# A change to a kernel

A Trainium2 kernel in raw Bass. Each change is traced through the code before it is run; then its result is given, and at the end why.

## The inputs

From the reference program:

~~~python
D_MODEL = 1024
BATCH = 1
SEQ = 256
DEPTH = 1
HEAD_DIM = 128
H_DELTA = D_MODEL // HEAD_DIM
DK_DELTA = HEAD_DIM
DV_DELTA = HEAD_DIM
CONV_WIDTH = 4
CHUNK = 64
H_DIFF = D_MODEL // HEAD_DIM
DH_DIFF = HEAD_DIM // 2
DV_DIFF = HEAD_DIM
Q_BLOCK = 128
N_BUCKETS = 32
MAX_DISTANCE = 128
N_EXPERTS = 32
TOP_K = 4
D_FF = D_MODEL
SWIGLU_LIMIT = 7.0
SWIGLU_ALPHA = 1.702
EXPERT_BLOCK = 256
EPS = 1e-6
W_DELTA_QK = H_DELTA * DK_DELTA
W_DELTA_V = H_DELTA * DV_DELTA
W_DIFF_QK = H_DIFF * 2 * DH_DIFF
W_DIFF_V = H_DIFF * DV_DIFF
CONV_CH = 2 * W_DELTA_QK + W_DELTA_V
IN_SPLITS = (W_DELTA_QK, W_DELTA_QK, W_DELTA_V, W_DELTA_V, H_DELTA, H_DELTA,
             W_DIFF_QK, W_DIFF_QK, W_DIFF_V, D_MODEL, D_MODEL)
D_IN = sum(IN_SPLITS)
kernel_name = 'hybrid_gdn_diffattn_moe_block'
_drawn_inputs = setup_inputs
def setup_inputs(seed: int = 0) -> dict:
    key = jax.random.key(seed)
    ks = jax.random.split(key, 24)
    def nrm(k, shape, scale):
        return scale * jax.random.normal(k, shape, jnp.float32)
    dt = jnp.exp(jax.random.uniform(ks[5], (DEPTH, H_DELTA), jnp.float32, math.log(1e-3), math.log(1e-1)))
    return {
        'x': nrm(ks[0], (BATCH, SEQ, D_MODEL), 1.0),
        'g_mix': 1.0 + nrm(ks[1], (DEPTH, D_MODEL), 0.02),
        'w_in': nrm(ks[2], (DEPTH, D_MODEL, D_IN), D_MODEL ** -0.5),
        'b_gate': nrm(ks[3], (DEPTH, 2, D_MODEL), 0.1),
        'conv_w': nrm(ks[4], (DEPTH, CONV_WIDTH, CONV_CH), CONV_WIDTH ** -0.5),
        'a_log': jnp.log(jax.random.uniform(ks[6], (DEPTH, H_DELTA), jnp.float32, 1.0, 16.0)),
        'dt_bias': dt + jnp.log(-jnp.expm1(-dt)),
        'g_delta_out': 1.0 + nrm(ks[7], (DEPTH, DV_DELTA), 0.02),
        'q_norm': 1.0 + nrm(ks[8], (DEPTH, DH_DIFF), 0.02),
        'k_norm': 1.0 + nrm(ks[9], (DEPTH, DH_DIFF), 0.02),
        'lambda_q1': nrm(ks[10], (DEPTH, DH_DIFF), 0.1),
        'lambda_k1': nrm(ks[11], (DEPTH, DH_DIFF), 0.1),
        'lambda_q2': nrm(ks[12], (DEPTH, DH_DIFF), 0.1),
        'lambda_k2': nrm(ks[13], (DEPTH, DH_DIFF), 0.1),
        'g_subln': 1.0 + nrm(ks[14], (DEPTH, DV_DIFF), 0.02),
        'rel_bias': nrm(ks[15], (N_BUCKETS, H_DIFF), 0.5),
        'w_o': nrm(ks[16], (DEPTH, D_MODEL, D_MODEL), D_MODEL ** -0.5),
        'g_ffn': 1.0 + nrm(ks[17], (DEPTH, D_MODEL), 0.02),
        'w_router': nrm(ks[18], (DEPTH, D_MODEL, N_EXPERTS), D_MODEL ** -0.5),
        'b_router': nrm(ks[19], (DEPTH, N_EXPERTS), 0.01),
        'w_up': nrm(ks[20], (DEPTH, N_EXPERTS, D_MODEL, 2 * D_FF), D_MODEL ** -0.5),
        'b_up': nrm(ks[21], (DEPTH, N_EXPERTS, 2 * D_FF), 0.02),
        'w_down': nrm(ks[22], (DEPTH, N_EXPERTS, D_FF, D_MODEL), D_FF ** -0.5),
        'b_down': nrm(ks[23], (DEPTH, N_EXPERTS, D_MODEL), 0.02),
    }
def setup_inputs(seed=0):
    import zlib
    import numpy as np
    out = dict(_drawn_inputs(seed))
    spreads = {}
    factors = {'lambda_q1': 5.385, 'b_up': 5.65, 'b_down': 6.483, 'g_delta_out': 3.145}
    for name, (base, spread) in spreads.items():
        noise = np.random.default_rng([zlib.crc32(name.encode()), seed]).standard_normal(out[name].shape)
        drawn = base * np.exp(spread * noise) if base else spread * noise
        out[name] = __import__('jax').numpy.asarray(drawn.astype(out[name].dtype))
    for name, factor in factors.items():
        out[name] = (out[name] * factor).astype(out[name].dtype)
    return out
~~~

## The kernel

This version passes the check below. Parts that the changes do not touch are left out, as marked.

~~~python
import math
from contextlib import ExitStack
import concourse.bass as bass
import numpy as np
from concourse import mybir
F32 = mybir.dt.float32
BF16 = mybir.dt.bfloat16
I32 = mybir.dt.int32
U32 = mybir.dt.uint32
ALU = mybir.AluOpType
ACT = mybir.ActivationFunctionType
AX_X = mybir.AxisListType.X
P = 128
EPS = 1e-6
LAM_INIT = 0.8 - 0.6 * math.exp(-0.3 * 0)
LIMIT = 7.0
ALPHA = 1.702
MAX_DISTANCE = 128
TOP_K = 4
SLOTS = 64
FUTURE = -1e30
def bucket_ranges(n_buckets, seq):
    exact = n_buckets // 2
    n = np.arange(seq)
    nf = np.maximum(n, 1).astype(np.float32)
    far = exact + (np.log(nf / exact) / math.log(MAX_DISTANCE / exact) * (n_buckets - exact)).astype(np.int32)
    b = np.where(n < exact, n, np.minimum(far, n_buckets - 1))
    return [(int(n[b == i].min()), int(n[b == i].max())) for i in range(n_buckets)]
def block_kernel(nc, x, g_mix, w_in, b_gate, conv_w, a_log, dt_bias, g_delta_out, q_norm, k_norm,
                 lambda_q1, lambda_k1, lambda_q2, lambda_k2, g_subln, rel_bias, w_o, g_ffn,
                 w_router, b_router, w_up, b_up, w_down, b_down, out):
    _, T, D = x.shape
    NB = T // P
    KC = D // P
    H = D // P
    E = w_router.shape[2]
    F = w_down.shape[2]
    NBUCK = rel_bias.shape[0]
    assert NB == 2 and KC == 8 and F == D and E == 32
    C_Q, C_K, C_V, C_Z, C_BA = 0, D, 2 * D, 3 * D, 4 * D
    C_QD = 4 * D + 2 * H
    C_KD, C_VD, C_GA, C_GB = C_QD + D, C_QD + 2 * D, C_QD + 3 * D, C_QD + 4 * D
    GROUPS = [C_K, C_Q, C_V, C_QD, C_KD, C_VD, C_Z, C_GA, C_GB]
    NPIECE = 2 * len(GROUPS)
    QD, KD, VD, Z, GA, GB = range(6)
    def w_place(n):
        return (8, 9, 6)[n % 3]
    NSLOT = 11
    PERIOD = 12
    TWICE = 5
    EARLY = {14: (0,), 15: (1,), 16: (2,), 17: (3, 4)}
    NEARLY = 5
    SLABS = 6 * E
    def slab_order():
        order = list(range(NSLOT))
        for s in range(NSLOT, SLABS, 6):
            behind = 5 if s < 48 else 3 if s < 66 else 1 if s < 90 else 0
            order += [s]
            order += range(s + 1, min(s + 6, SLABS))
            order.remove(s)
            order.insert(min(order.index(s + 1) + behind, len(order)) if s + 1 < SLABS else len(order), s)
        return order
    def occupant_before(s):
        return s - 6 if s % 6 == TWICE else s - PERIOD
    SLAB_ORDER = slab_order()
    assert sorted(SLAB_ORDER) == list(range(SLABS))
    COPIES = 32
    WARM = 20
    UP_ORDER = [(c, n) for c in range(6) for n in range(2)] + [(c, n) for n in range(2) for c in (6, 7)]
# ... lines 70 to 74 left out
    after = {}
    def put(i, *its):
        after.setdefault(i, []).extend(its)
# ... lines 78 to 104 left out
        put(22 + 2 * h, ("aw", h))
        put(23 + 2 * h, ("a2", h))
        put(24 + 2 * h, ("a3", h))
    for i in after:
        after[i].sort(key=lambda it: {"aw": 0, "a2": 0, "a1": 2}.get(it[0], 1))
    put(46, ("mt", 0), ("mt", 1))
    put(39, ("odn",))
    put(41, ("oan",))
    sched = []
    extra = {2: [("ba",)], 4: [("gc",)], 5: [("gr",)], 8: [("E",)], 12: [("nr", 0)], 19: [("kq", 0, 0)], 20: [("kq", 0, 1)],
             21: [("kq", 1, 0)], 22: [("kq", 1, 1)]}
    for t in range(24):
        sched.append(("tile", t))
        if 4 <= t < 20:
            sched.append(("nsum", t - 4))
        sched += extra.get(t, [])
    for i in range(48):
        sched.append(("pj", i // 2, i % 2))
        sched += after.get(i, [])
    USES_A = {"kq", "kt", "vt", "n2", "y1", "y2", "y3", "yt", "s1", "o0", "ks", "qs", "o1"}
    nA = {it: i for i, it in enumerate([it for it in sched if it[0] in USES_A])}
    nB = {it: i for i, it in enumerate([it for it in sched if it[0] in ("qt", "ktd")])}
    ROOTS = ["x", "k", "qd", "kd", "oa", "od", "r0", "r1"]
    ctx = ExitStack()
    with ctx:
        ctx.enter_context(nc.allow_non_contiguous_dma(reason="small parameter vectors"))
        def sb(name, shape, dt=F32):
            return ctx.enter_context(nc.sbuf_tensor(name, shape, dt))
        def sem(name):
            return ctx.enter_context(nc.semaphore(name))
        ring = sb("ring", [P, NSLOT, 4 * D])
        xt = sb("xt", [P, NB, D])
        hT = ring[:, 10, 0:2 * D].rearrange("p (c t) -> p c t", c=KC)
        buf_c = ring[:, 10, 2 * D:4 * D]
        buf_a = sb("buf_a", [P, 2 * D])
        buf_b = sb("buf_b", [P, 2 * D])
        consts = sb("consts", [P, 5, P])
        plan = sb("plan", [P, 768])
        ident, tri, negm, gdor, gsubr = (consts[:, i, :] for i in range(5))
        bup3 = sb("bup3", [96, 2 * D], BF16)
        wrt = sb("wrt", [P, KC, E])
        brow = sb("brow", [P, E])
        tri_b = sb("tri_b", [P, P], BF16)
        ones_b = sb("ones_b", [P, P], BF16)
        iota_s = sb("iota_s", [P, P])
        iota_e = sb("iota_e", [P, E])
        seleye = sb("seleye", [96, 160], BF16)
        selE = sb("selE", [96, SLOTS], BF16)
        ones = sb("ones", [P, 1])
        par = sb("par", [P, 112])
        wba = sb("wba", [P, KC, 2 * H])
        sm = sb("sm", [P, 600])
        nr_i = sb("nr_i", [1, 2], I32)
        def heads_of(ap):
            return ap.rearrange("p (b h j) -> p b h j", b=NB, h=H)
        kqT = ring[:, 0, :].rearrange("p (h b s j) -> p h b s j", h=H, b=NB, s=2)
        Vp = heads_of(ring[:, 1, 0:2 * D])
        EP = heads_of(ring[:, 1, 2 * D:])
# ... lines 163 to 178 left out
        sqb = ring[:, 4, 2304:3328].rearrange("p (i t) -> p i t", i=4)
        atq = ring[:, 4, 0:2 * D].rearrange("p (h t) -> p h t", h=H)
        atk = ring[:, 4, 2 * D:].rearrange("p (h t) -> p h t", h=H)
        NBU = 2 * D // 4
# ... lines 183 to 190 left out
        aT = [ring[:, 5, 2304 + 384 * i:2304 + 384 * (i + 1)].rearrange("p (k q) -> p k q", k=3) for i in range(2)]
        tmpg = [ring[:, 5, 3 * D + 512 * i:3 * D + 512 * (i + 1)] for i in range(2)]
        junk = ring[:, 7, 2 * D:3 * D]
        gbias = ring[:, 7, 0:2 * D].rearrange("p (g d) -> p g d", g=2)
        xn = buf_a[:, :].rearrange("p (b d) -> p b d", b=NB)
        qdt = xn
        OD = xn
        kdt = buf_b[:, :].rearrange("p (b d) -> p b d", b=NB)
        OA = kdt
        OA_h = heads_of(buf_b[:, :])
        OD_h = heads_of(buf_a[:, :])
        gz = buf_c[:, :].rearrange("p (b d) -> p b d", b=NB)
        gz_h = heads_of(buf_c[:, :])
        sq_c = gz
        mixT = hT
        pb = ctx.enter_context(nc.psum_tensor("pb", [P, 8, 512], F32))
        psA = pb[:, 2:4, :].rearrange("p b (h j) -> p (b h) j", h=4)
        psA2 = pb[:, 2:4, :].rearrange("p b (h s j) -> p (b h) s j", h=2, s=2)
        psA_f = pb[:, 2:4, :].rearrange("p b j -> p (b j)")
        psB = pb[:, 4:6, :].rearrange("p b (h j) -> p (b h) j", h=4)
        psG = pb[:, 2:6, :].rearrange("p b (h j) -> p (b h) j", h=4)
        r_dram = nc.dram_tensor("t5_rows", [8, COPIES, 384], F32)
        m_dram = nc.dram_tensor("m_blocks", [64, 1024], F32)
        t_dram = nc.dram_tensor("t_blocks", [64, 1024], F32)
        at = [0]
        def small(n=16):
            at[0] += n
            return sm[:, at[0] - n:at[0]]
        def small_bh():
            return small(16).rearrange("p (b h) -> p b h", b=2)
        ba_a, beta, t1, t2, gg, gc, egc, bhat, kinv, qeps, so, rsd, odss, oss = (small_bh() for _ in range(14))
        kx, kw, ow, ox = (small_bh() for _ in range(4))
# ... lines 223 to 240 left out
        GT = moe2[:, 1536:1792]
# ... lines 242 to 269 left out
        s_sq, s_nmm = sem("norm_squares_ready"), sem("norm_sums_done")
        s_bap, s_bact, s_bdve = sem("beta_a_projected"), sem("beta_a_act_steps"), sem("beta_a_dve_steps")
        s_ug, s_gcp, s_gc, s_grow = sem("g_ready"), sem("gc_summed"), sem("gc_ready"), sem("gc_rows_turned")
        s_kdd, s_kda, s_dif, s_dex = sem("kdec_difference"), sem("kdec_ready"), sem("decay_difference"), sem("decay_ready")
        s_psA, s_psAf = sem("psA_steps_done"), sem("psA_steps_taken")
        s_psB, s_psBf = sem("psB_steps_done"), sem("psB_steps_taken")
        s_mst, s_m32, s_tc, s_tst = sem("m_stored"), sem("m_blocks_loaded"), sem("inverse_blocks_ready"), sem("inverse_stored")
        s_t0 = [sem(f"inverse_loaded_{b}") for b in range(NB)]
        s_tc0 = sem("inverse_blocks_started")
        s_t0z, s_off, s_s0 = sem("t0_zeroed"), sem("m_diagonal_cleared"), sem("s0_ready")
        s_var, s_root = sem("variance_ready"), sem("inverse_root_ready")
        s_sqp, s_red = sem("qd_kd_squared"), sem("qd_kd_reduced")
        s_kds = sem("kd_scaled")
        s_lam = sem("lambda_ready")
        s_lg, s_nm, s_ex = sem("logits_done"), sem("row_max_ready"), sem("exp_done")
        s_aw, s_atr, s_aT = sem("attn_weights_ready"), sem("attn_transposed"), sem("attnT_ready")
        s_od, s_ode = sem("attn_output_done"), sem("attn_output_taken")
        s_oap, s_oar = sem("oa_squared"), sem("oa_reduced")
        s_gbl = sem("gate_bias_loaded")
        s_gs, s_gm, s_gd = sem("gate_tanh_done"), sem("gate_product_done"), sem("gain_product_done")
        s_mix, s_mtr, s_mixT = sem("mix_ready"), sem("mix_transposed"), sem("mixT_ready")
# ... lines 291 to 308 left out
        def w_piece(n):
            if n < NPIECE:
                c = GROUPS[n // 2] + 512 * (n % 2)
                return win[:, c:c + 512].rearrange("(k p) n -> p k n", p=P)
            return w_o[0][:, 512 * (n - NPIECE):512 * (n - NPIECE) + 512].rearrange("(k p) n -> p k n", p=P)
        def piece_at(n):
            return ring[:, w_place(n), :].rearrange("p (k n) -> p k n", n=512)
        def piece_count(n):
            return 16 * (n // 3 + 1)
        def slot(s):
            m = s % PERIOD
            return ring[:, TWICE if m == PERIOD - 1 else m, :]
        @block.sync
        def _(sp):
            def slab(s):
                e, j = s // 6, s % 6
                if j < 4:
                    return w_up[0, e][j * 2 * P:(j + 1) * 2 * P, :].rearrange("(p c) n -> p (c n)", c=2)
                return w_down[0, e][(j - 4) * 4 * P:(j - 3) * 4 * P, :].rearrange("(p c) n -> p (c n)", c=4)
            def consumed(r, s):
                e, j = s // 6, s % 6
                if j == 3:
                    sp.wait_ge(s_up, r * E + e + 1)
                elif j == 5:
                    sp.wait_ge(s_dn, r * E + e + 1)
                else:
                    sp.wait_ge(s_sused, r * (4 * E) + 4 * e + (1, 2, 3, 0, 4)[j])
            def load(s):
                sp.dma_start(slot(s), slab(s)).then_inc(s_slab[s % PERIOD], 16)
            sp.dma_start(rows2[0:8, :], g_mix[0:1].rearrange("a (t p) -> (a t) p", p=P)).then_inc(s_gmx, 16)
            def piece_used(n):
                if n < 6:
                    sp.wait_ge(s_pj, 4 * (n + 1))
                elif n < NPIECE:
                    sp.wait_ge(s_pj, 24 + no_b[((n - 6) // 2, 1, n % 2)] + 1)
                else:
                    sp.wait_ge(s_wo, n - NPIECE + 3)
# ... lines 346 to 360 left out
            for n in range(NPIECE + 2):
# ... lines 362 to 365 left out
                if n == 8:
                    sp.wait_ge(s_psAf, nA[("kq", 1, 1)] + 1)
                    for b in range(NB):
                        for d in range(4):
# ... lines 370 to 408 left out
        def _(pool):
            n = [0]
            def link(ins):
                n[0] += 1
                ins.then_inc(s_pool, 1)
                pool.wait_ge(s_pool, n[0])
            link(pool.memset(ident, 0.0))
            pool.affine_select(out=ident, in_=ident, compare_op=ALU.not_equal, fill=1.0, base=0, pattern=[[-1, P]], channel_multiplier=1).then_inc(s_ident, 1)
            pool.wait_ge(s_ident, 1)
            pool.memset(tri, 1.0)
            pool.memset(negm, 0.0)
            pool.memset(ones[:, :], 1.0)
            pool.memset(ones_b[:, :], 1.0)
            pool.memset(seleye[:, :], 0.0)
            link(pool.memset(tri_b[:, :], 1.0))
            pool.affine_select(out=tri, in_=tri, compare_op=ALU.is_ge, fill=0.0, base=0, pattern=[[1, P]], channel_multiplier=-1)
            pool.affine_select(out=negm, in_=negm, compare_op=ALU.is_ge, fill=FUTURE, base=0, pattern=[[1, P]], channel_multiplier=-1)
            link(pool.affine_select(out=tri_b[:, :], in_=tri_b[:, :], compare_op=ALU.is_gt, fill=0.0, base=0, pattern=[[1, P]], channel_multiplier=-1))
            for i in range(3):
                v = seleye[32 * i:32 * i + 32, :].rearrange("p (r e) -> p r e", e=32)
                link(pool.affine_select(out=v, in_=v, compare_op=ALU.not_equal, fill=1.0, base=0, pattern=[[0, 5], [-1, 32]], channel_multiplier=1))
# ... lines 430 to 436 left out
            link(ins)
            pool.dma_start(r_dram.ap(), rowbuf[:, None, 0:384].to_broadcast([8, COPIES, 384])).then_inc(s_t5st, 16)
            pool.wait_ge(s_piece[0], 16)
            pool.dma_start(bup_f[:, 0:NBU], b_up[0].rearrange("e (q f) -> (e q) f", q=4)).then_inc(s_bupld, 16)
# ... lines 441 to 484 left out
            for b in range(NB):
                pool.tensor_tensor(OA_h[:, b], OA_h[:, b], gdor[:, None, :].to_broadcast([P, H, P]), ALU.mult).then_inc(s_gd, 1)
            pool.wait_ge(s_mtr, 4)
            link(pool.memset(ys, 0.0))
# ... lines 489 to 492 left out
        def _(act_e):
            sc = nc.scalar
            n = [0]
            def link(ins):
                n[0] += 1
                ins.then_inc(s_act, 1)
                act_e.wait_ge(s_act, n[0])
# ... lines 500 to 509 left out
            def root(name, y, w):
                act_e.wait_ge(s_var, ROOTS.index(name) + 1)
                sc.activation(y, w, ACT.Sqrt).then_inc(s_root, 1)
            root("x", rr, rt2)
            act_e.wait_ge(s_piece[0], 16)
            act_e.dma_start(wba[:, :, :], win[:, C_BA:C_BA + 2 * H].rearrange("(k p) n -> p k n", p=P)).then_inc(s_wba, 16)
            act_e.dma_start(rowbuf[:, 384:384 + NBUCK], rel_bias.rearrange("b h -> h b")).then_inc(s_rbld, 16)
            act_e.dma_start(dtb, dt_bias[0:1, :].to_broadcast([P, H])).then_inc(s_small, 16)
# ... lines 518 to 520 left out
            def tok2(ap):
                return ap.rearrange("p (b j) -> p b j", b=2)
            def silu_out(t):
                return vT[:, t - 16, :].rearrange("p (b j) -> p b j", b=2) if t >= 16 else kqT[:, t % 8, :, t // 8, :]
            def conv_tanh(t):
                act_e.wait_ge(s_conv, t + 1)
                if t >= 3:
                    act_e.wait_ge(s_silu, t - 2)
                sc.activation(sg[:, t % 3, :], acc[:, t % 3, :], ACT.Tanh).then_inc(s_sig, 1)
            def square(t):
                act_e.wait_ge(s_silu, t + 1)
                if t >= 4:
                    act_e.wait_ge(s_nmm, t - 3)
                sc.activation(tok2(sqb[:, t % 4, :]), silu_out(t), ACT.Square).then_inc(s_sq, 1)
            def takeA(it, dst, src=psA):
                act_e.wait_ge(s_psA, nA[it] + 1)
                sc.copy(dst, src).then_inc(s_psAf, 1)
            def mix_taken(b, n_):
                act_e.wait_ge(s_mtr, 2 * b + n_ + 1)
                sc.copy(mixT[:, 4 * n_:4 * n_ + 4, b * P:(b + 1) * P], pb[:, 6 + n_, :].rearrange("p (c t) -> p c t", c=4)).then_inc(s_mixT, 1)
            def take_turned_weights(h):
                act_e.wait_ge(s_atr, h + 1)
                if h >= 2:
                    act_e.wait_ge(s_od, h - 1)
                sc.copy(aT[h % 2], pb[:, 6, 0:3 * P].rearrange("p (k q) -> p k q", k=3)).then_inc(s_aT, 1)
            for it in sched:
                if it[0] == "tile":
                    t = it[1]
                    act_e.wait_ge(s_pj, t + 1)
                    if t >= 3:
                        act_e.wait_ge(s_conv, t - 2)
                    sc.copy(raw[:, t % 3, :], pb[:, t % 2, 0:T]).then_inc(s_pjf, 1)
                    if t >= 1:
                        conv_tanh(t - 1)
                    if 2 <= t < 18:
                        square(t - 2)
                elif it[0] == "kt":
                    conv_tanh(23)
                elif it[0] == "ba":
                    act_e.wait_ge(s_bap, 1)
                    act_e.wait_ge(s_small, 32)
                    sc.activation(alog, alog, ACT.Exp)
                    sc.activation(t1, pb[:, 6, 384:416].rearrange("p (b n) -> p b n", b=2)[:, :, 0:H], ACT.Exp, scale=-1.0).then_inc(s_bact, 1)
                    act_e.wait_ge(s_bdve, 1)
                    link(sc.activation(t2, t2, ACT.Exp, scale=-1.0))
                    sc.activation(t2, t2, ACT.Ln, bias=1.0).then_inc(s_bact, 1)
                    act_e.wait_ge(s_lam, 1)
                    sc.activation(lamv[:, 0:2], lamv[:, 0:2], ACT.Exp).then_inc(s_lam, 1)
                elif it[0] == "gc":
                    act_e.wait_ge(s_gc, 1)
                    sc.activation(egc, gc, ACT.Exp).then_inc(s_bact, 1)
                elif it[0] == "E":
                    act_e.wait_ge(s_kdd, 1)
# ... lines 574 to 596 left out
                elif it[0] == "qt":
                    b = it[1]
                    act_e.wait_ge(s_psB, nB[it] + 1)
                    sc.copy(atq[:, :, b * P:(b + 1) * P], psB).then_inc(s_psBf, 1)
                elif it[0] == "pj" and it[2] == 1:
                    q = it[1]
# ... lines 603 to 612 left out
                    if g in (QD, KD):
                        sc.copy((qdt, kdt)[g][:, b, cols], src).then_inc(s_pjf, 1)
                    elif g == VD:
                        act_e.wait_ge(s_psAf, nA[("vt", 1)] + 1)
                        sc.copy(vd[:, b, cols], src).then_inc(s_pjf, 1)
                    else:
                        i = q - no_b[(Z, 0, 0)]
# ... lines 620 to 640 left out
                elif it[0] == "a3":
                    h = it[1]
                    act_e.wait_ge(s_od, h + 1)
                    for b in range(NB):
                        src = pb[:, 7, 256 * (h % 2) + b * P:256 * (h % 2) + (b + 1) * P]
                        sc.activation(junk[:, (h % 2) * 256 + b * P:(h % 2) * 256 + (b + 1) * P], src, ACT.Square, accum_out=odss[:, b, h:h + 1])
                    sc.copy(OD_h[:, :, h], pb[:, 7, 256 * (h % 2):256 * (h % 2) + 256].rearrange("p (b j) -> p b j", b=NB)).then_inc(s_ode, 1)
            for n_ in range(2):
                mix_taken(1, n_)
            def half_squares(b, n_):
                if b and n_:
                    act_e.wait_ge(s_x1q, 2)
                else:
                    act_e.wait_ge(s_x1, 2 * b + n_ + 1)
                sc.activation(moe2[:, 512 * n_:512 * n_ + 512], xt[:, b, 512 * n_:512 * n_ + 512], ACT.Square, accum_out=ssp[:, b, n_:n_ + 1]).then_inc(s_sst, 1)
            def take_turned(b, n_):
                act_e.wait_ge(s_xtr1, 2 * b + n_ + 1)
                sc.copy(x1T[:, 4 * n_:4 * n_ + 4, b * P:(b + 1) * P], pb[:, n_, :].rearrange("p (c t) -> p c t", c=4)).then_inc(s_x1T, 1)
            def root_of_squares(b):
                act_e.wait_ge(s_var, ROOTS.index(f"r{b}") + 1)
                act_e.wait_ge(s_sst, 2 * b + 2)
                sc.activation(rt2[:, b:b + 1], ssp[:, b, 1:2], ACT.Sqrt, bias=ss[:, b:b + 1], scale=1.0 / D).then_inc(s_root, 1)
# ... lines 663 to 674 left out
            def take_rows(k):
                act_e.wait_ge(s_gath, k + 1)
                act_e.wait_ge(s_xtr, 2 * k)
                sc.copy(xgt, pb[:, 3, :]).then_inc(s_xgt, 1)
            act_e.wait_ge(s_gath, 1)
            for i in range(2):
                sc.copy(sgm[:, 256 * i:256 * i + 256], pb[:, 3, 256 * i:256 * i + 256]).then_inc(s_xgt, 1)
            act_e.wait_ge(s_gtt, 1)
            sc.copy(GT, pb[:, 1, 0:T]).then_inc(s_GT, 1)
            act_e.wait_ge(s_plan, 1)
            nr = act_e.value_load(nr_i[0:1, 0:1], min_val=1, max_val=T // SLOTS)
            with act_e.Fori(0, nr) as r:
                with act_e.Fori(0, E) as e:
# ... lines 688 to 693 left out
                    act_e.wait_ge(s_comb, k + 1)
                    sc.copy(GT, pb[:, 2, 0:T]).then_inc(s_GT, 1)
                    for j in range(2):
                        act_e.wait_ge(s_actr, 2 * k + j + 1)
                        sc.copy(moe2[:, 512 + 256 * j:768 + 256 * j], pb[:, j, 0:256]).then_inc(s_actT, 1)
                    act_e.wait_ge(s_dn, k + 1)
                    sc.copy(ys, pb[:, 2, :]).then_inc(s_ys, 1)
            for b in range(NB):
                act_e.wait_ge(s_fin, 2 * b + 2)
                sc.copy(xt[:, b, 512:1024], pb[:, 5 + 2 * b, :]).then_inc(s_resa, 1)
                act_e.wait_ge(s_resa, b + 1)
                act_e.dma_start(out[0, b * P:(b + 1) * P, 512:1024], xt[:, b, 512:1024]).then_inc(s_out, 16)
        @block.vector
        def _(dve):
            v = nc.vector
            n = [0]
            def link(ins):
                n[0] += 1
                ins.then_inc(s_dve, 1)
                dve.wait_ge(s_dve, n[0])
            def roots(name, y, x_, w):
                v.reciprocal(w, x_).then_inc(s_var, 1)
                dve.wait_ge(s_root, ROOTS.index(name) + 1)
                link(v.tensor_tensor(w, y, y, ALU.mult))
                link(v.tensor_tensor(w, x_, w, ALU.mult))
                link(v.tensor_scalar(w, w, -0.5, 1.5, ALU.mult, ALU.add))
                link(v.tensor_tensor(y, y, w, ALU.mult))
# ... lines 721 to 723 left out
            for b in range(NB):
                v.tensor_scalar(xn[:, b, :], xt[:, b, :], rr[:, b:b + 1], None, ALU.mult).then_inc(s_xn, 1)
            dve.wait_ge(s_gmt, 1)
            link(v.tensor_copy(gmix_c, pb[:, 7, 0:8]))
            for i in range(4):
                b, c0 = i % 2, 4 * (i // 2)
                dve.wait_ge(s_tr, i + 1)
                v.tensor_tensor(hT[:, c0:c0 + 4, b * P:(b + 1) * P], pb[:, 2 + i, :].rearrange("p (c t) -> p c t", c=4),
                                gmix_c[:, c0:c0 + 4, None].to_broadcast([P, 4, P]), ALU.mult).then_inc(s_hT, 1)
            dve.wait_ge(s_ptr, 1)
            v.tensor_scalar(par[:, 0:96], pb[:, 6, 0:96], 0.5, None, ALU.mult)
# ... lines 735 to 739 left out
            def silu_out(t):
                return vT[:, t - 16, :].rearrange("p (b j) -> p b j", b=2) if t >= 16 else kqT[:, t % 8, :, t // 8, :]
            def tok2(ap):
                return ap.rearrange("p (b j) -> p b j", b=2)
            def conv(t):
                dve.wait_ge(s_pjf, t + 1)
                if t >= 3:
                    dve.wait_ge(s_silu, t - 2)
                a, src = acc[:, t % 3, :], raw[:, t % 3, :]
                tap = t ^ 8 if t < 16 else t
                link(v.tensor_scalar(a, src, conv_c[:, 3, tap:tap + 1], None, ALU.mult))
                for d in (1, 2, 3):
                    ins = v.scalar_tensor_tensor(out=a[:, d:], in0=src[:, 0:T - d], scalar=conv_c[:, 3 - d, tap:tap + 1], in1=a[:, d:], op0=ALU.mult, op1=ALU.add)
                    if d < 3:
                        link(ins)
                ins.then_inc(s_conv, 1)
                dve.wait_ge(s_conv, t + 1)
            def silu(t):
                dve.wait_ge(s_sig, t + 1)
                v.scalar_tensor_tensor(out=silu_out(t), in0=tok2(sg[:, t % 3, :]), scalar=1.0, in1=tok2(acc[:, t % 3, :]), op0=ALU.add, op1=ALU.mult).then_inc(s_silu, 1)
            def takeA(it):
                dve.wait_ge(s_psA, nA[it] + 1)
            def gate_product(q):
                g, b, n_ = items_b[q]
                i = q - no_b[(Z, 0, 0)]
                cols = slice(512 * n_, 512 * n_ + 512)
                dve.wait_ge(s_gs, i - 3)
                if g == GA:
                    v.scalar_tensor_tensor(out=gz[:, b, cols], in0=tmpg[i % 2], scalar=1.0, in1=gz[:, b, cols], op0=ALU.add, op1=ALU.mult).then_inc(s_gm, 1)
                else:
                    link(v.scalar_tensor_tensor(out=OD[:, b, cols], in0=tmpg[i % 2], scalar=1.0, in1=OD[:, b, cols], op0=ALU.add, op1=ALU.mult))
                    v.tensor_tensor(OD[:, b, cols], OD[:, b, cols], OA[:, b, cols], ALU.add).then_inc(s_mix, 1)
                    dve.sem_inc(s_gm, 1)
            def per_head(dst, col):
                for h in range(H):
                    ins = v.tensor_scalar(dst[:, h], psA[:, h], col[:, h:h + 1], None, ALU.mult)
                ins.then_inc(s_psAf, 1)
            for it in sched:
                if it[0] == "tile":
                    conv(it[1])
                    if it[1] >= 1:
                        silu(it[1] - 1)
                elif it[0] == "ba":
                    dve.wait_ge(s_bact, 1)
                    link(v.tensor_scalar(beta, t1, 1.0, None, ALU.add))
                    link(v.reciprocal(beta, beta))
                    psa = pb[:, 6, 384:416].rearrange("p (b n) -> p b n", b=2)[:, :, H:2 * H]
                    link(v.tensor_tensor(ba_a, psa, dtb[:, None, :].to_broadcast([P, NB, H]), ALU.add))
                    v.scalar_tensor_tensor(out=t2, in0=ba_a, scalar=-1.0, in1=ba_a, op0=ALU.mult, op1=ALU.max).then_inc(s_bdve, 1)
                    dve.wait_ge(s_lamld, 16 * 4)
                    link(v.tensor_tensor(lamrow[:, 0, :], lamrow[:, 0, :], lamrow[:, 1, :], ALU.mult))
                    link(v.tensor_tensor(lamrow[:, 2, :], lamrow[:, 2, :], lamrow[:, 3, :], ALU.mult))
# ... lines 792 to 794 left out
                    link(v.scalar_tensor_tensor(out=gg, in0=ba_a, scalar=0.0, in1=t2, op0=ALU.max, op1=ALU.add))
                    v.scalar_tensor_tensor(out=gg, in0=gg, scalar=-1.0, in1=alog[:, None, :].to_broadcast([P, NB, H]), op0=ALU.mult, op1=ALU.mult).then_inc(s_ug, 1)
                    dve.wait_ge(s_lam, 2)
                    link(v.tensor_tensor(lamc[:, 0:1], lamv[:, 1:2], lamv[:, 0:1], ALU.subtract))
                    link(v.tensor_scalar(lamc[:, 0:1], lamc[:, 0:1], -LAM_INIT, None, ALU.add))
                elif it[0] == "gc":
                    dve.wait_ge(s_gcp, 1)
                    v.tensor_copy(gc, pb[:, 6, 416:432].rearrange("p (b h) -> p b h", b=2)).then_inc(s_gc, 1)
                elif it[0] == "E":
                    dve.wait_ge(s_bact, 3)
                    dve.wait_ge(s_gc, 1)
                    v.tensor_scalar(negc, egc[:, 1, :], -1.0, None, ALU.mult)
                    dve.wait_ge(s_grow, 1)
                    dve.wait_ge(s_const, 1)
                    link(v.tensor_tensor(kdec, psG[:, 0:H, P - 1], gc[:, 0, :], ALU.subtract))
                    dve.sem_inc(s_kdd, 1)
                    for b in range(NB):
                        for h in range(H):
                            ins = v.scalar_tensor_tensor(out=EP[:, b, h], in0=psG[:, b * H + h], scalar=gc[:, b, h:h + 1], in1=negm, op0=ALU.subtract, op1=ALU.add)
                        ins.then_inc(s_dif, 1)
                elif it == ("nr", 0):
                    dve.wait_ge(s_nmm, 8)
                    link(v.tensor_scalar(kx, pb[:, 7, 0:16].rearrange("p (b h) -> p b h", b=2), EPS, None, ALU.add))
                    link(v.reciprocal(kw, kx))
                    link(v.tensor_tensor(bhat, beta, kw, ALU.mult))
                    roots("k", kinv, kx, kw)
                    link(v.tensor_tensor(kinv, kinv, kx, ALU.mult))
                elif it == ("nr", 1):
                    dve.wait_ge(s_nmm, 16)
                    link(v.tensor_scalar(qeps, pb[:, 6, 432:448].rearrange("p (b h) -> p b h", b=2), EPS, P * EPS, ALU.add, ALU.mult))
                elif it[0] == "kq":
                    _, b, hf = it
                    takeA(it)
                    dve.wait_ge(s_dex, 2)
                    for i in range(4):
                        h = 4 * hf + i
                        ins = v.scalar_tensor_tensor(out=Mt[:, b, h], in0=psA2[:, i, 0], scalar=bhat[:, b, h:h + 1], in1=EP[:, b, h], op0=ALU.mult, op1=ALU.mult)
                    link(ins)
# ... lines 833 to 882 left out
                elif it[0] == "nk":
# ... lines 884 to 888 left out
                    for b in range(NB):
                        kv = kdt[:, b, :].rearrange("p (g d) -> p g d", d=64)
                        v.tensor_tensor(kv, kv, rk[:, 16 * b:16 * b + 16, None].to_broadcast([P, 16, 64]), ALU.mult).then_inc(s_kds, 1)
                elif it[0] == "ktd":
                    b = it[1]
                    dve.wait_ge(s_psB, nB[it] + 1)
                    v.tensor_scalar(atk[:, :, b * P:(b + 1) * P], psB, qkn_c, None, ALU.mult).then_inc(s_psBf, 1)
                elif it[0] == "os":
                    dve.wait_ge(s_oap, it[1] + 1)
# ... lines 898 to 937 left out
                elif it[0] == "a1":
# ... lines 939 to 949 left out
                    link(v.tensor_reduce(mx[:, h % 2, 2:4], l[:, :, T:T + P], AX_X, ALU.max))
                    v.tensor_scalar(nmx[:, h % 2], mx[:, h % 2], -1.0, None, ALU.mult).then_inc(s_nm, 1)
                elif it[0] == "aw":
                    h = it[1]
# ... lines 954 to 965 left out
            def residual(b, n_):
                half_ = slice(512 * n_, 512 * n_ + 512)
                dve.wait_ge(s_wo, 2 * b + n_ + 1)
                v.tensor_tensor(xt[:, b, half_], xt[:, b, half_], pb[:, 2 + 2 * b + n_, :], ALU.add).then_inc(s_x1, 1)
            def inverse_rms(b):
                x_, y, w_ = ss[:, b:b + 1], rr[:, b:b + 1], rt2[:, b:b + 1]
                dve.wait_ge(s_sst, 2 * b + 2)
                link(v.scalar_tensor_tensor(out=lg[:, b, 0:1], in0=ssp[:, b, 1:2], scalar=1.0 / D, in1=x_, op0=ALU.mult, op1=ALU.add))
                dve.wait_ge(s_root, ROOTS.index(f"r{b}") + 1)
                link(v.reciprocal(y, w_))
                link(v.scalar_tensor_tensor(out=w_, in0=y, scalar=lg[:, b, 0:1], in1=y, op0=ALU.mult, op1=ALU.mult))
                link(v.tensor_scalar(w_, w_, -0.5, 1.5, ALU.mult, ALU.add))
                link(v.tensor_tensor(y, y, w_, ALU.mult))
            def first_square_mean(b):
                dve.wait_ge(s_sst, 2 * b + 1)
                v.tensor_scalar(ss[:, b:b + 1], ssp[:, b, 0:1], 1.0 / D, EPS, ALU.mult, ALU.add).then_inc(s_var, 1)
                dve.wait_ge(s_var, ROOTS.index(f"r{b}") + 1)
            def choose(b):
                dve.wait_ge(s_lr, b + 1)
                link(v.scalar_tensor_tensor(out=lg[:, b, :], in0=pb[:, 2 + b, 0:E], scalar=rr[:, b:b + 1], in1=brow[:, :], op0=ALU.mult, op1=ALU.add))
                link(v.max(top8[:, b, :], lg[:, b, :]))
                link(v.max_index(idx_u[:, b, :], top8[:, b, :], lg[:, b, :]))
                link(v.tensor_tensor(oh4[:, b], iota_e[:, None, :].to_broadcast([P, TOP_K, E]), idx_u[:, b, 0:TOP_K, None].to_broadcast([P, TOP_K, E]), ALU.is_equal))
                v.tensor_reduce(chob[:, b, :], oh4[:, b].rearrange("p j e -> p e j"), AX_X, ALU.max).then_inc(s_cho, 1)
                v.tensor_scalar(t4[:, b:b + 1], top8[:, b, 0:1], -1.0, None, ALU.mult).then_inc(s_top, 1)
            def gates():
                dve.wait_ge(s_tex, NB)
                link(v.reciprocal(s4, s4))
                link(v.tensor_tensor(wtop, wtop, s4[:, :, None].to_broadcast([P, NB, TOP_K]), ALU.mult))
                dve.wait_ge(s_cho, NB)
                link(v.tensor_tensor(oh4, oh4, wtop[:, :, :, None].to_broadcast([P, NB, TOP_K, E]), ALU.mult))
                link(v.tensor_reduce(gat, oh4.rearrange("p b j e -> p b e j"), AX_X, ALU.add))
            residual(0, 0)
            residual(0, 1)
            dve.wait_ge(s_ml, 16 * 3)
            v.tensor_tensor(wrt[:, :, :], wrt[:, :, :], gffn_c[:, :, None].to_broadcast([P, KC, E]), ALU.mult).then_inc(s_wrt, 1)
            first_square_mean(0)
            inverse_rms(0)
# ... lines 1004 to 1019 left out
            def select(col):
                for b in range(NB):
                    v.tensor_scalar(sel[:, b, :], iota_s[:, 0:SLOTS], posm[:, b, col], rr[:, b:b + 1], ALU.is_equal, ALU.mult).then_inc(s_sel, 1)
# ... lines 1023 to 1036 left out
            def take_gathered(i, bank):
                v.tensor_tensor(xg.rearrange("p (h j) s -> p j h s", h=2)[:, 2 * i:2 * i + 2],
                                pb[:, bank, 256 * i:256 * i + 256].rearrange("p (j h s) -> p j h s", j=2, h=2),
                                gffn_pairs.rearrange("p (h j) -> p j h", h=2)[:, 2 * i:2 * i + 2, :, None].to_broadcast([P, 2, 2, SLOTS]), ALU.mult).then_inc(s_xg, 1)
            for s_ in (s_glu, s_lin, s_actT):
                dve.sem_inc(s_, 2)
# ... lines 1043 to 1057 left out
            with dve.Fori(0, nr) as r:
                with dve.Fori(0, E) as e:
# ... lines 1060 to 1066 left out
                    for n_ in range(2):
                        cols = slice(256 * n_, 256 * n_ + 256)
                        dve.wait_ge((s_up0, s_up)[n_], k + 1)
                        pairs = pb[:, n_, :].rearrange("p (f two) -> p f two", two=2)
                        v.tensor_scalar(glu[:, cols], pairs[:, :, 0], LIMIT, None, ALU.min).then_inc(s_glu, 1)
                        v.tensor_scalar(lin[:, cols], pairs[:, :, 1], LIMIT, -LIMIT, ALU.min, ALU.max).then_inc(s_lin, 1)
                        dve.wait_ge(s_sgm, 2 * k + n_ + 1)
# ... lines 1074 to 1085 left out
        def _(pe):
# ... lines 1087 to 1090 left out
            pe.wait_ge(s_gmx, 16)
            nc.tensor.transpose(pb[:, 7, 0:8], rows2[0:8, :], ident[0:8, 0:8]).then_inc(s_gmt, 1)
            for i in range(4):
                b, c0 = i % 2, 4 * (i // 2)
# ... lines 1095 to 1098 left out
                if i == 0:
                    pe.wait_ge(s_par, 16 * 6)
                    nc.tensor.transpose(pb[:, 6, 0:96], par_rows[0:96, :], ident[0:96, 0:96])
                    nc.tensor.transpose(pb[:, 6, 128:146], rows2[0:18, :], ident[0:18, 0:18]).then_inc(s_ptr, 1)
            def mix_turn(b, n_):
                pe.wait_ge(s_mix, 2 * b + n_ + 1)
                if b:
                    pe.wait_ge(s_mixT, n_ + 1)
                else:
                    pe.wait_ge(s_ode, H)
                for c in range(4):
                    ins = nc.tensor.transpose(pb[:, 6 + n_, c * P:(c + 1) * P], OD[:, b, 512 * n_ + c * P:512 * n_ + (c + 1) * P], ident)
                ins.then_inc(s_mtr, 1)
            def startA(it):
                if nA[it]:
                    pe.wait_ge(s_psAf, nA[it])
            def heads(it, lhs, rhs):
                startA(it)
                for h in range(H):
                    ins = mm(psA[:, h], lhs(h), rhs(h), start=True, stop=True)
                ins.then_inc(s_psA, 1)
            for it in sched:
# ... lines 1121 to 1139 left out
                    for c in range(4 * hf, 4 * hf + 4):
                        ins = mm(pb[:, q % 2, :], hT[:, c, b * P:(b + 1) * P], piece_at(n)[:, c, :], start=(c == 0), stop=(c == KC - 1))
                    if hf:
                        ins.then_inc(s_pj, 1)
                elif it[0] == "nsum":
                    i = it[1]
                    pe.wait_ge(s_sq, i + 1)
                    if i == 0:
                        pe.wait_ge(s_const, 1)
                    for b in range(NB):
                        c = 432 * (i // 8) + b * H + i % 8
                        ins = mm(pb[:, 7 - i // 8, c:c + 1], sqb[:, i % 4, b * P:(b + 1) * P], ones[:, :], start=True, stop=True)
                    ins.then_inc(s_nmm, 1)
                elif it[0] == "ba":
                    pe.wait_ge(s_wba, 16)
                    pe.wait_ge(s_parc, 1)
                    for b in range(NB):
                        for c in range(KC):
                            ins = mm(pb[:, 6, 384 + 16 * b:400 + 16 * b], hT[:, c, b * P:(b + 1) * P], wba[:, c, :], start=(c == 0), stop=(c == KC - 1))
                    ins.then_inc(s_bap, 1)
                elif it[0] == "gc":
                    pe.wait_ge(s_ug, 1)
                    pe.wait_ge(s_const, 1)
                    for b in range(NB):
                        ins = mm(pb[:, 6, 416 + 8 * b:424 + 8 * b], tri, gg[:, b, :], start=True, stop=True)
                    ins.then_inc(s_gcp, 1)
                elif it[0] == "gr":
                    pe.wait_ge(s_gc, 1)
# ... lines 1168 to 1252 left out
                elif it[0] == "a3":
# ... lines 1254 to 1262 left out
                    mm(pb[:, 7, o_ + P:o_ + 2 * P], aT[h % 2][:, 1], val[1], start=False, stop=True)
                    mm(pb[:, 7, o_:o_ + P], aT[h % 2][:, 2], val[0], start=True, stop=True).then_inc(s_od, 1)
            def w_o_half(b, n_):
                if b == 0:
                    pe.wait_ge(s_piece[(NPIECE + n_) % 3], piece_count(NPIECE + n_))
                if n_ == 0:
                    pe.wait_ge(s_mixT, 2 * b + 2)
                for c in range(KC):
                    if b and n_ and c == 4:
                        turn(1, 0)
                    ins = mm(pb[:, 2 + 2 * b + n_, :], mixT[:, c, b * P:(b + 1) * P], piece_at(NPIECE + n_)[:, c, :], start=(c == 0), stop=(c == KC - 1))
                ins.then_inc(s_wo, 1)
            def turn(b, n_):
                pe.wait_ge(s_x1, 2 * b + n_ + 1)
                if b:
                    pe.wait_ge(s_x1T, n_ + 1)
                for c in range(4):
                    ins = nc.tensor.transpose(pb[:, n_, c * P:(c + 1) * P], xt[:, b, 512 * n_ + c * P:512 * n_ + (c + 1) * P], ident)
                ins.then_inc(s_xtr1, 1)
            def route(b, n_):
                if not (b and n_):
                    pe.wait_ge(s_x1T, 2 * b + n_ + 1)
                for c in range(4 * n_, 4 * n_ + 4):
                    if b and c in (4, 6):
                        pe.wait_ge(s_xTl, c // 2 - 1)
                    ins = mm(pb[:, 2 + b, 0:E], x1T[:, c, b * P:(b + 1) * P], wrt[:, c, :], start=(c == 0), stop=(c == KC - 1))
                if n_:
                    ins.then_inc(s_lr, 1)
            def awake(n, bank=2):
                for _ in range(n):
                    mm(pb[:, bank, :], ones_b[0:96, :], bup3[0:96, 0:512], start=True, stop=True)
            def open_sum(b):
                mm(pb[:, 5 + 2 * b, :], ident, xt[:, b, 512:1024], start=True, stop=True, skip_group_check=True)
# ... lines 1296 to 1328 left out
            def gather(k):
                for b in range(NB):
                    pe.wait_ge(s_sel, 2 * k + b + 1)
                    for n_ in range(2):
                        ins = mm(pb[64 * n_:64 * n_ + 64, 3, :], sel[:, b, :], xt[:, b, 512 * n_:512 * n_ + 512], start=(b == 0), stop=(b == NB - 1), skip_group_check=True)
                ins.then_inc(s_gath, 1)
            def turn_rows(rows, i, bank):
                for j in range(2):
                    at_ = 256 * i + j * P
                    ins = nc.tensor.transpose(pb[:, bank, at_:at_ + P], rows[:, 2 * P * i + j:2 * P * i + 2 * P:2], ident)
                ins.then_inc(s_xtr, 1)
            def combine_quarter(b, n_):
                rows = slice(64 * n_, 64 * n_ + 64)
                return mm(pb[:, 4 + 2 * b + n_, :], GT[rows, b * P:(b + 1) * P], ys[rows, :], start=False, stop=True, skip_group_check=True)
            def combine():
                for b in range(NB):
                    for n_ in range(2):
                        ins = combine_quarter(b, n_)
                return ins
# ... lines 1348 to 1418 left out
_INS = ["x", "g_mix", "w_in", "b_gate", "conv_w", "a_log", "dt_bias", "g_delta_out", "q_norm", "k_norm",
        "lambda_q1", "lambda_k1", "lambda_q2", "lambda_k2", "g_subln", "rel_bias", "w_o", "g_ffn",
        "w_router", "b_router", "w_up", "b_up", "w_down", "b_down"]
def kernel(**inputs):
# ... lines 1423 to 1426 left out
    for name in _INS:
        a = np.ascontiguousarray(inputs[name])
        arrays[f"in_{name}_dram"] = a
        args.append(nc.dram_tensor(f"in_{name}_dram", a.shape, mybir.dt.from_np(a.dtype), kind="ExternalInput").ap())
    o = nc.dram_tensor("out_dram", inputs["x"].shape, F32, kind="ExternalOutput").ap()
# ... lines 1432 to 1435 left out
~~~

## The check

Each version is built for the chip and then run in the instruction-level simulator with its race detector on. The run must end, and the outputs must be finite and agree with the reference within bounds. A version can fail by a data race, a semaphore race, a deadlock, NaN or inf, wrong values, a read of memory that it has not written, or a refusal by the build. The simulator fills memory that was never written with NaN and refuses most reads of bytes that still belong to an earlier tile.

## Change 1, to the kernel above

~~~diff
--- before.py
+++ after.py
@@ -111,8 +111,8 @@
     put(39, ("odn",))
     put(41, ("oan",))
     sched = []
-    extra = {2: [("ba",)], 4: [("gc",)], 5: [("gr",)], 8: [("E",)], 12: [("nr", 0)], 19: [("kq", 0, 0)], 20: [("kq", 0, 1)],
-             21: [("kq", 1, 0)], 22: [("kq", 1, 1)]}
+    extra = {2: [("ba",)], 3: [("bt",)], 5: [("gc",)], 6: [("gr",)], 9: [("E",)], 12: [("nc", 0)], 13: [("nt", 0)], 14: [("nr", 0)],
+             19: [("kq", 0, 0)], 20: [("nc", 1), ("kq", 0, 1)], 21: [("nt", 1), ("kq", 1, 0)], 22: [("kq", 1, 1)]}
     for t in range(24):
         sched.append(("tile", t))
         if 4 <= t < 20:
@@ -150,7 +150,7 @@
         iota_e = sb("iota_e", [P, E])
         seleye = sb("seleye", [96, 160], BF16)
         selE = sb("selE", [96, SLOTS], BF16)
-        ones = sb("ones", [P, 1])
+        pick = sb("pick", [P, 15])
         par = sb("par", [P, 112])
         wba = sb("wba", [P, KC, 2 * H])
         sm = sb("sm", [P, 600])
@@ -197,6 +197,8 @@
         OD = xn
         kdt = buf_b[:, :].rearrange("p (b d) -> p b d", b=NB)
         OA = kdt
+        ba_rows = [buf_b[64 * b:64 * b + 2 * H, 0:P] for b in range(NB)]
+        norm_rows = [[buf_b[64 * b:64 * b + H, P * (i + 1):P * (i + 2)] for b in range(NB)] for i in range(2)]
         OA_h = heads_of(buf_b[:, :])
         OD_h = heads_of(buf_a[:, :])
         gz = buf_c[:, :].rearrange("p (b d) -> p b d", b=NB)
@@ -278,6 +280,8 @@
         s_tc0 = sem("inverse_blocks_started")
         s_t0z, s_off, s_s0 = sem("t0_zeroed"), sem("m_diagonal_cleared"), sem("s0_ready")
         s_var, s_root = sem("variance_ready"), sem("inverse_root_ready")
+        s_bar, s_brow = sem("beta_a_rows_summed"), sem("beta_a_rows_copied")
+        s_nrow, s_nt = sem("norm_rows_copied"), sem("norm_rows_turned")
         s_sqp, s_red = sem("qd_kd_squared"), sem("qd_kd_reduced")
         s_kds = sem("kd_scaled")
         s_lam = sem("lambda_ready")
@@ -417,7 +421,9 @@
             pool.wait_ge(s_ident, 1)
             pool.memset(tri, 1.0)
             pool.memset(negm, 0.0)
-            pool.memset(ones[:, :], 1.0)
+            pool.memset(pick[:, 0:7], 0.0)
+            pool.memset(pick[:, 8:15], 0.0)
+            pool.memset(pick[:, 7:8], 1.0)
             pool.memset(ones_b[:, :], 1.0)
             pool.memset(seleye[:, :], 0.0)
             link(pool.memset(tri_b[:, :], 1.0))
@@ -557,6 +563,16 @@
                 elif it[0] == "kt":
                     conv_tanh(23)
                 elif it[0] == "ba":
+                    act_e.wait_ge(s_bar, 1)
+                    for b in range(NB):
+                        ins = sc.copy(ba_rows[b], pb[64 * b:64 * b + 2 * H, 6, 0:P])
+                    ins.then_inc(s_brow, 1)
+                elif it[0] == "nc":
+                    act_e.wait_ge(s_nmm, 8 * it[1] + 8)
+                    for b in range(NB):
+                        ins = sc.copy(norm_rows[it[1]][b], pb[64 * b:64 * b + H, 7 - it[1], 0:P])
+                    ins.then_inc(s_nrow, 1)
+                elif it[0] == "bt":
                     act_e.wait_ge(s_bap, 1)
                     act_e.wait_ge(s_small, 32)
                     sc.activation(alog, alog, ACT.Exp)
@@ -779,7 +795,7 @@
                     conv(it[1])
                     if it[1] >= 1:
                         silu(it[1] - 1)
-                elif it[0] == "ba":
+                elif it[0] == "bt":
                     dve.wait_ge(s_bact, 1)
                     link(v.tensor_scalar(beta, t1, 1.0, None, ALU.add))
                     link(v.reciprocal(beta, beta))
@@ -813,14 +829,14 @@
                             ins = v.scalar_tensor_tensor(out=EP[:, b, h], in0=psG[:, b * H + h], scalar=gc[:, b, h:h + 1], in1=negm, op0=ALU.subtract, op1=ALU.add)
                         ins.then_inc(s_dif, 1)
                 elif it == ("nr", 0):
-                    dve.wait_ge(s_nmm, 8)
-                    link(v.tensor_scalar(kx, pb[:, 7, 0:16].rearrange("p (b h) -> p b h", b=2), EPS, None, ALU.add))
+                    dve.wait_ge(s_nt, 1)
+                    link(v.tensor_scalar(kx, pb[:, 7, 432:448].rearrange("p (b h) -> p b h", b=2), EPS, None, ALU.add))
                     link(v.reciprocal(kw, kx))
                     link(v.tensor_tensor(bhat, beta, kw, ALU.mult))
                     roots("k", kinv, kx, kw)
                     link(v.tensor_tensor(kinv, kinv, kx, ALU.mult))
                 elif it == ("nr", 1):
-                    dve.wait_ge(s_nmm, 16)
+                    dve.wait_ge(s_nt, 2)
                     link(v.tensor_scalar(qeps, pb[:, 6, 432:448].rearrange("p (b h) -> p b h", b=2), EPS, P * EPS, ALU.add, ALU.mult))
                 elif it[0] == "kq":
                     _, b, hf = it
@@ -1146,16 +1162,28 @@
                     pe.wait_ge(s_sq, i + 1)
                     if i == 0:
                         pe.wait_ge(s_const, 1)
-                    for b in range(NB):
-                        c = 432 * (i // 8) + b * H + i % 8
-                        ins = mm(pb[:, 7 - i // 8, c:c + 1], sqb[:, i % 4, b * P:(b + 1) * P], ones[:, :], start=True, stop=True)
+                    h = i % H
+                    for b in range(NB):
+                        ins = mm(pb[64 * b:64 * b + H, 7 - i // H, 0:P], pick[:, 7 - h:15 - h], sqb[:, i % 4, b * P:(b + 1) * P], start=(h == 0), stop=(h == H - 1), skip_group_check=True)
                     ins.then_inc(s_nmm, 1)
+                elif it[0] == "nt":
+                    pe.wait_ge(s_nrow, it[1] + 1)
+                    for b in range(NB):
+                        at_ = slice(64 * b, 64 * b + H)
+                        ins = nc.tensor.transpose(pb[:, 7 - it[1], 432 + H * b:432 + H * b + H], norm_rows[it[1]][b], ident[at_, at_])
+                    ins.then_inc(s_nt, 1)
                 elif it[0] == "ba":
                     pe.wait_ge(s_wba, 16)
                     pe.wait_ge(s_parc, 1)
-                    for b in range(NB):
-                        for c in range(KC):
-                            ins = mm(pb[:, 6, 384 + 16 * b:400 + 16 * b], hT[:, c, b * P:(b + 1) * P], wba[:, c, :], start=(c == 0), stop=(c == KC - 1))
+                    for c in range(KC):
+                        for b in range(NB):
+                            ins = mm(pb[64 * b:64 * b + 2 * H, 6, 0:P], wba[:, c, :], hT[:, c, b * P:(b + 1) * P], start=(c == 0), stop=(c == KC - 1), skip_group_check=True)
+                    ins.then_inc(s_bar, 1)
+                elif it[0] == "bt":
+                    pe.wait_ge(s_brow, 1)
+                    for b in range(NB):
+                        at_ = slice(64 * b, 64 * b + 2 * H)
+                        ins = nc.tensor.transpose(pb[:, 6, 384 + 2 * H * b:384 + 2 * H * (b + 1)], ba_rows[b], ident[at_, at_])
                     ins.then_inc(s_bap, 1)
                 elif it[0] == "gc":
                     pe.wait_ge(s_ug, 1)
~~~

### Trace

**Step 1. The hunks in order.**
- Schedule `extra`: `bt` is added at tile 3, `gc`/`gr`/`E` move to 5/6/9, `nc`/`nt`/`nr` 0 come at 12/13/14, and `nc` 1 and `nt` 1 at 20 and 21.
- `ones` [128,1] becomes `pick` [128,15].
- New views `ba_rows` (buf_b columns 0:128) and `norm_rows` (columns 128:384), at partitions 0.. and 64...
- Four semaphores: `s_bar`, `s_brow`, `s_nrow`, `s_nt`.
- Pool: three memsets of `pick`.
- ScalarE: `ba` and `nc` copy PSUM rows to buf_b, and the old `ba` body becomes `bt`.
- VectorE: `ba` becomes `bt`, and both `nr` branches wait on `s_nt`. `nr` 0 reads bank 7 at 432:448.
- TensorE: `nsum` accumulates rows, `ba` has swapped operands, and `nt` and `bt` transpose.

**Step 2. The `pick` window.** Does `pick[:, 7 - h:15 - h]` select row h? For h=0 the slice is 7:15, with the one at local column 0. For h=3 it is 4:12, with the one at 3. For h=7 it is 0:8, with the one at 7. Memsets 0:7, 7:8 and 8:15 write all 15 columns before the following `link(...)`. `nsum` 0 still waits on `s_const`, the same publication that covered `ones`. The tensor adds 56 bytes before padding.

**Step 3. Accumulation of `nsum`.** For i=0..7 the output is bank 7, columns 0:128, partitions 0:8 (b=0) and 64:72 (b=1). For i=8..15 it is bank 6. `start=(h == 0)` holds at i=0 and i=8.

Can one group's start clear the other's bits? The Trainium skill's PSUM page says first_mm clears a bank by 32-partition quadrants written. These are quadrants 0 and 2, so the groups are independent. The unchanged `gather` has the same interleaving on partitions 0 and 64 of bank 3.

Can another start enter between? Bank 7's group spans tiles 4 to 11, and `nt` 0 comes at 13. Bank 6's group spans tiles 12 to 19. `bt` (tile 3) and `gc` (tile 5) use bank 6 before it, and `nt` 1 (tile 21) after it. `gr` and `kq` target banks 2 to 5, and tile products banks 0 and 1. No printed start intrudes. Row h ends as zeros plus the token sums of head h, which is the needed value.

**Step 4. `ba` and `bt`.** `wba[:, c, :]` is [128,16] stationary and `hT` [128,128] moving, so the output is [16,128] at partitions 0:16 and 64:80, bank 6. The old contents there, the `par` transposes, are guarded by the kept `pe.wait_ge(s_parc, 1)`. The c loop goes 0..7 with start at 0 and stop at 7 in separate quadrants.

ScalarE waits `s_bar` 1, copies, and increments `s_brow` on the second copy. Its queue is FIFO. PE waits `s_brow` 1 and transposes [16,128] with `ident[64:80, 64:80]`, a true 16x16 identity. Outputs are 384:400 and 400:416, exactly the columns ScalarE and VectorE read as before. `s_bap` fires on the second transpose, and matmuls complete in program order. Values and bounds agree.

**Step 5. Row tiles in `bt` and `nt`.** The two transposes contract over partitions starting at 0 and 64, which are different row tiles, and both write one bank across all 128 partitions with no wait between. Can these collide? The PSUM page warns that different row tiles may not write one bank × quadrant at the same time, and reports an error when they do. Here the pairs are 16 and 8 columns, issued back to back. On silicon this is a real hazard.

For the check, both writes are on one engine, to disjoint columns, with no accumulation across them. The data are right in queue order. Whether the race detector models row-tile concurrency cannot be read from these lines. This remains the principal open risk.

**Step 6. Cycles around `bt`.** PE at tile 3 needs `s_brow`, which ScalarE raises after its tile 2. That trip does `conv_tanh(1)` and `square(0)`, needing `s_conv` 2 and `s_silu` 1. VectorE gives `silu(0)` in its tile 1 trip and waits on nothing later.

ScalarE's `bt` then waits `s_bap`, which PE gives after `s_brow`, and `s_bdve` from VectorE's own `bt`. VectorE first finishes `conv(3)` and `silu(2)`. ScalarE has already done raw copy 3 and `conv_tanh(2)` by then. The chain closes. `gc` at tile 5 waits `s_ug` from `bt`, which is earlier on every queue.

**Step 7. Cycles around `nc`, `nt`, `nr`.** `nc` 0 waits `s_nmm` 8. PE does `nsum` 7 after tile 11, needing `s_sq` 8, which `square(7)` gives in ScalarE's tile 9 trip. `nt` 0 after tile 13 waits `s_nrow` 1, from ScalarE after tile 12. `nr` 0 on VectorE waits `s_nt` 1.

The second trip: `nsum` 15 sits at tile 19 and needs `square(15)` from ScalarE's tile 17 trip, so `s_nmm` reaches 16 before `nc` 1 at tile 20. `nt` 1 at 21 waits `s_nrow` 2. Each semaphore has one incrementing engine and thresholds 1 and 2, so no other increment can meet a wait. ScalarE's `nr` branch is left out, and the root order in `ROOTS` does not change.

**Step 8. Bank conflicts between engines.** While ScalarE reads bank 7 in `nc` 0, PE's `nsum` 8 and later write bank 6. `nt` 0 writes bank 7 only after `s_nrow`. `nsum` 8 could meet VectorE's `gc` read of bank 6, but PE at `gr` is ordered after `s_gc`. `gc` on PE waits `s_ug`, which follows both the ScalarE and VectorE reads of 384:416. `nc` 1's read of bank 6 follows `nsum` 15, and `nt` 1 waits for that read. No unordered pair of engines appears.

**Step 9. Bytes of buf_b.** The copies write partitions 0:16 and 64:80 (`ba`) and 0:8 and 64:72 (`nc`) before the transposes read exactly those rows. They start at 0 or 64 on both sides. Is the area free? The printed owners are `kdt` and `OA`. The printed `kdt` projection writes come with `pj`, each behind `s_pj` from PE, which follows `nt` 1 in PE's ordered queue, so its reads are finished. Other early views of buf_b may lie in the left-out lines, which do not show here.

**Step 10. Values into `nr`.** `norm_rows` [8,128] transposes to 432+8b..440+8b. The `(b h)` view gives b stride 8, matching `kx` and `qeps`. For q, the location 432:448 of bank 6 equals the old one. For k, 0:16 moved to 432:448 of bank 7, and the read moved with it.

**Step 11. Forecast.** Shapes, indices, counts and orders close. The riskiest new access is the pair of transposes from row tiles 0 and 64 into one bank, which only PE queue order closes. A hidden occupant of buf_b is second. The forecast is a pass, with that bank conflict as the likeliest failure.

Verdict before the run: it passes the check (chance of passing: 66 in 100).

### Result

The version failed with a data race.

~~~text
PsumBankConflict: PSUM bank conflict (core 0): PE WRITE(pb) and the earlier PE WRITE(pb) both use PSUM bank 6, partitions 0-31, and nothing orders them: the earlier instruction is PE instruction #88 and engine PE is only synchronized with PE instructions through #79. PSUM collision: two Tensor Engine matmuls from different row tiles (stationary operands at SBUF partitions 0 and 64, tiling mode 32x128) write the same PSUM bank quadrant (partitions 0-127 and 0-127) without ordering. The PE array runs different row tiles of one tiling mode concurrently; on trn2 this is NRT error 1004 (PSUM_COLLISION) at 4 or more fp32 columns per matmul and silently wrong sums at 1-2 columns.
Prior Instruction I-3228 :  PE Matmult wait:S[beta_a_rows_copied]>=1 out=[dt.float32@pb_set+3456:[[4096, 128], [1, 16]]] in=[dt.float32@consts_set:[[640, 16], [1, 16]], dt.float32@buf_b_set:[[2048, 16], [1, 128]]] start_tensor_calc=True stop_tensor_calc=True is_transpose=True tile_size=(32, 128) tile_position=(0, 0) 
Current Instruction I-3229 :  PE Matmult out=[dt.float32@pb_set+3472:[[4096, 128], [1, 16]]] in=[dt.float32@consts_set+41024:[[640, 16], [1, 16]], dt.float32@buf_b_set+131072:[[2048, 16], [1, 128]]] start_tensor_calc=True stop_tensor_calc=True is_transpose=True tile_size=(32, 128) tile_position=(64, 0)  update:S[beta_a_projected]++1
~~~

## Trying a fix

Step 5 found this: #88 is `bt`'s transpose at row tile 0, the current instruction its partner at row tile 64, both writing bank 6, synchronized only through #79. `nt` repeats the slip. Each pair needs a completion wait between its transposes; a separate semaphore keeps consumers' counts.

~~~diff
--- before.py
+++ after.py
@@ -283,4 +283,5 @@
         s_bar, s_brow = sem("beta_a_rows_summed"), sem("beta_a_rows_copied")
         s_nrow, s_nt = sem("norm_rows_copied"), sem("norm_rows_turned")
+        s_half = sem("first_row_tile_turned")
         s_sqp, s_red = sem("qd_kd_squared"), sem("qd_kd_reduced")
         s_kds = sem("kd_scaled")
@@ -1172,4 +1173,7 @@
                         at_ = slice(64 * b, 64 * b + H)
                         ins = nc.tensor.transpose(pb[:, 7 - it[1], 432 + H * b:432 + H * b + H], norm_rows[it[1]][b], ident[at_, at_])
+                        if b == 0:
+                            ins.then_inc(s_half, 1)
+                            pe.wait_ge(s_half, it[1] + 2)
                     ins.then_inc(s_nt, 1)
                 elif it[0] == "ba":
@@ -1185,4 +1189,7 @@
                         at_ = slice(64 * b, 64 * b + 2 * H)
                         ins = nc.tensor.transpose(pb[:, 6, 384 + 2 * H * b:384 + 2 * H * (b + 1)], ba_rows[b], ident[at_, at_])
+                        if b == 0:
+                            ins.then_inc(s_half, 1)
+                            pe.wait_ge(s_half, 1)
                     ins.then_inc(s_bap, 1)
                 elif it[0] == "gc":
~~~

The first transpose of each pair raises `s_half` on completion, and the second waits for it. The order `bt`, `nt` 0, `nt` 1 gives counts 1, 2, 3, matching the thresholds; only the TensorE queue raises or waits, so no cycle arises. The cost is one more semaphore. `s_bap` and `s_nt` keep their counts. An occupant of `buf_b` in left-out lines remains the likeliest hidden fault. Chance of passing: 83 in 100.

The patched version passed the check.

The run confirms that a completion wait inside each pair clears the conflict; the patched version was not run on a chip. It cures the fault in `bt` and `nt`, though no run tested the `nt` hunk alone. It gives up the pair's overlap. "Each pair needs a completion wait" is too strong: operands starting at one partition would do too. The forecast's hidden `buf_b` occupant was a guess at left-out lines.

## Why change 1 failed

The rule is on the Trainium skill's PSUM page: different row tiles may not write one bank × quadrant at the same time, even at disjoint columns, and software must order them. Before the change, `ba` and `nsum` wrote these sums with operands spanning all 128 partitions, so neither used two row tiles. A chip would be at risk too: the transposes write 16 or 8 fp32 columns, above the measured threshold for the error.

The trace in hindsight. Step 5 reached the right pair and the right skill rule and called it a real hazard on silicon, but discounted it for the check because both writes are "on one engine, to disjoint columns". Queue order is enough for two TensorE matmuls or transposes except across row tiles of one tiling mode that write the same PSUM bank and quadrant. `64 * b` in `ba_rows` and the absence of any wait inside the `bt` loop were enough, with that rule, to see that nothing orders the pair. Step 11 repeated the mistake by saying that queue order closes the pair.

The same fault stood in `nt`: `norm_rows` also starts at 0 and 64, and its two transposes share bank 7, then bank 6. The failing run stopped before it.

Step 8's "No unordered pair of engines appears" looked only across engines, while the pair was within PE.

To carry over. When a change makes two TensorE matmuls or transposes of one tiling mode with no completion wait between them take operands from different start partitions, check whether their outputs share a PSUM bank and quadrant; queue order and disjoint columns do not make different row tiles of one tiling mode safe.
